# A change to a kernel

A Trainium2 kernel in Tile. Each change is traced through the code before it is run; then its result is given, and at the end why.

## The inputs

From the reference program:

~~~python
D_MODEL = 1024
BATCH = 1
SEQ = 256
DEPTH = 2
CHUNK = 64
N_META = 16
CONV_WIDTH = 31
POOL_WINDOWS = (2, 4, 8, 16)
N_POOL_GROUPS = len(POOL_WINDOWS)
POOL_GROUP = D_MODEL // N_POOL_GROUPS
D_FF = 2816
N_EXPERTS = 8
TOP_K = 2
D_FF_EXPERT = 3584
N_MIX_A = (DEPTH + 1) // 2
N_MIX_B = DEPTH // 2
N_DENSE = (DEPTH + 1) // 2
N_MOE = DEPTH // 2
RMS_EPS = 1e-6
LN_EPS = 1e-5
DEPTH_2 = 1
HEAD_DIM = 64
NSA_HEADS = 8
NSA_KV_GROUPS = 2
NSA_HPG = NSA_HEADS // NSA_KV_GROUPS
NSA_WIDTH = NSA_HEADS * HEAD_DIM
NSA_KV_WIDTH = NSA_KV_GROUPS * HEAD_DIM
CMP_LEN = 32
CMP_STRIDE = 16
CMP_HIDDEN = 2 * HEAD_DIM
SLC_BLOCK = 64
SLC_TOPN = 16
WINDOW = 512
MOBA_HEADS = 8
MOBA_WIDTH = MOBA_HEADS * HEAD_DIM
MOBA_BLOCK = 256
MOBA_TOPK = 3
TOTAL_HEADS = NSA_HEADS + MOBA_HEADS
Q_CHUNK = 32
COL_WIDTHS = (NSA_WIDTH, 6 * NSA_KV_WIDTH, 3 * NSA_HEADS, NSA_WIDTH, 3 * MOBA_WIDTH, MOBA_WIDTH, 2 * D_MODEL)
DEPTH_3 = 1
LRU_W = 256
LRU_BLOCKS = 4
LRU_BLOCK_W = LRU_W // LRU_BLOCKS
def setup_inputs(seed=0):
    out = dict(first_inputs(seed))
    for name, value in second_inputs(seed + 1).items():
        if name != "x":
            out[name + "_2"] = value
    for name, value in third_inputs(seed + 2).items():
        if name != "x":
            out[name + "_3"] = value
    return out
def setup_inputs(seed=0):
    import zlib
    import numpy as np
    out = dict(_drawn_inputs(seed))
    spreads = {}
    factors = {'cmp_pe_k_2': 8.0,
     'norm_mix_g_3': 5.151,
     'lru_ba_3': 26.22,
     'lru_bx_3': 8.0,
     'mlstm_ig_b_3': 64.0,
     'norm_ffn_g_3': 5.549,
     'final_norm_g_3': 7.673}
    for name, (base, spread) in spreads.items():
        noise = np.random.default_rng([zlib.crc32(name.encode()), seed]).standard_normal(out[name].shape)
        drawn = base * np.exp(spread * noise) if base else spread * noise
        out[name] = __import__('jax').numpy.asarray(drawn.astype(out[name].dtype))
    for name, factor in factors.items():
        out[name] = (out[name] * factor).astype(out[name].dtype)
    return out
~~~

## The kernel

This version passes the check below. Parts that the changes do not touch are left out, as marked.

~~~python
# ... lines 1 to 5 stand in the diff
from concourse import mybir
F32 = mybir.dt.float32
F32R = mybir.dt.float32r
I32 = mybir.dt.int32
AF = mybir.ActivationFunctionType
OP = mybir.AluOpType
AX = mybir.AxisListType
PSUM = bass.MemoryType.PSUM
P = 128
D = 1024
KC = D // P
SEQ = 256
NMETA = 16
T0 = SEQ + NMETA
TAPS = 31
FF = 2816
NE = 8
FE = 3584
# ... lines 24 to 31 stand in the diff
class Kit:
    def __init__(self, ctx, tc):
        self.tc, self.nc = tc, tc.nc
        self.rows, self.pre, self.done, self.pieces, self.wide, self.turn = {}, {}, {}, 2, True, 0
        self.const = ctx.enter_context(tc.tile_pool(name="const", bufs=1, reuse_waits="tile"))
        self.bufs, self.order, self.nth = {"raw": 5, "big": 5}, ("raw",), 0
        self.rawp = ctx.enter_context(tc.tile_pool(name="rawp", bufs=1))
        self.hip = ctx.enter_context(tc.tile_pool(name="hip", bufs=3))
        self.lop = ctx.enter_context(tc.tile_pool(name="lop", bufs=2))
        self.ps = ctx.enter_context(tc.tile_pool(name="ps", bufs=1, space=PSUM))
        nc = self.nc
        jp = self.const.tile([P, P], F32, name="jp")
        nc.gpsimd.iota(jp, pattern=[[1, P]], base=0, channel_multiplier=-1,
                       allow_small_or_imprecise_dtypes=True)
        self.ident = self.const.tile([P, P], F32, name="ident")
        nc.vector.tensor_scalar(self.ident, jp, 0.0, None, op0=OP.is_equal)
        self.identr = self.const.tile([P, P], F32R, name="identr")
        nc.vector.tensor_copy(self.identr, self.ident)
        self.upper = self.const.tile([P, P], F32R, name="upper")
        nc.vector.tensor_scalar(self.upper, jp, 0.0, None, op0=OP.is_gt)
        self.jp = jp
        self.slots = self.const.tile([P, 2 * P], F32, name="slots")
        nc.gpsimd.iota(self.slots, pattern=[[1, 2 * P]], base=0, channel_multiplier=0,
                       allow_small_or_imprecise_dtypes=True)
        self.mean_w = self.const.tile([P, P], F32, name="mean_w")
        nc.vector.memset(self.mean_w, 1.0 / D)
        self.ones = self.const.tile([P, P], F32, name="ones")
        nc.vector.memset(self.ones, 1.0)
        self.onesr = self.const.tile([P, P], F32R, name="onesr")
        nc.vector.tensor_copy(self.onesr, self.ones)
        self.eps = self.const.tile([P, 3], F32, name="eps")
        nc.vector.memset(self.eps[:, 2:3], 4e-6)
        nc.vector.memset(self.eps[:, 0:1], 1e-6)
        nc.vector.memset(self.eps[:, 1:2], 1e-5)
    def mm_tile(self, shape, name="mm"):
        self.turn = 1 - self.turn if self.wide else 0
        return self.ps.tile(shape, F32, tag=("mm", "sc")[self.turn], name=name, bufs=2)
    def sc_tile(self, shape, name="sc"):
        return self.ps.tile(shape, F32, tag="sc", name=name, bufs=2)
    def acc_tile(self, shape, name="acc"):
        return self.ps.tile(shape, F32, tag="acc", name=name, bufs=2)
    def tp_tile(self, shape, dt=F32, name="tp"):
        return self.ps.tile(shape, dt, tag="tp", name=name, bufs=2)
    def stream(self, parts, key=None, turn=False):
        if key in self.done:
            return self.done.pop(key)
        raw = self.pre.pop(key, None) if key is not None else None
        return self.parts_of(self.load(parts) if raw is None else raw, turn)
    def load(self, parts):
        nc = self.nc
        if not isinstance(parts, (list, tuple)):
            parts = [parts]
        if parts[0].shape[1] == KC:
            a, n = KC, sum(v.shape[2] for v in parts)
        else:
            a, n = sum(v.shape[1] for v in parts), parts[0].shape[2]
        raw = self.raw_tile([P, a, n], self.order[self.nth % len(self.order)])
        self.nth += 1
        at = 0
        for v in parts:
            if parts[0].shape[1] == KC:
                nc.sync.dma_start(raw[:, :, at:at + v.shape[2]], v)
                at += v.shape[2]
            else:
                nc.sync.dma_start(raw[:, at:at + v.shape[1], :], v)
                at += v.shape[1]
        return raw
    def raw_tile(self, shape, tag="big", name="raw", dt=F32):
        pool = self.more if tag == "more" else self.rawp
        return pool.tile(shape, dt, tag=tag, name=name, bufs=self.bufs[tag])
    def parts_of(self, raw, turn=False):
        nc = self.nc
        _, a, n = raw.shape
        hi = self.hip.tile([P, a, n], F32R, tag="whi", name="whi")
        lo = self.lop.tile([P, a, n], F32R, tag="wlo", name="wlo")
        if turn:
            for y in range(2):
                r, h, l = (t[:, :, y * P:(y + 1) * P].rearrange("p a (x d) -> p a x d", x=2) if t is raw else
                           t.rearrange("p a (x y d) -> p a x y d", x=2, y=2)[:, :, :, y, :]
                           for t in (raw, hi, lo))
                nc.scalar.copy(h, r)
# ... lines 113 to 115 left out
        for k in range(0, a, step):
            ks = slice(k, min(k + step, a))
            nc.scalar.copy(hi[:, ks, :], raw[:, ks, :])
# ... lines 119 to 125 left out
    def split(self, hi, lo, src):
        self.nc.scalar.copy(hi, src)
# ... lines 128 to 133 left out
    def load_rows(self, queue, groups, vr):
        at = 0
        for _, ap in groups:
            for r0 in range(0, ap.shape[0], 16):
                r1 = min(r0 + 16, ap.shape[0])
                queue.dma_start(vr[at + r0:at + r1, 0:ap.shape[1]], ap[r0:r1])
            at += ap.shape[0]
    def load_vectors(self, name, queue, groups, vr, heat=0):
# ... lines 142 to 144 left out
        at = 0
        if any(ap.shape[1] < D for _, ap in groups):
            nc.vector.memset(vr[0:R], 0.0)
        for names, ap in groups:
            for k, n in enumerate(names):
                self.rows[n] = vec, at + k
            at += ap.shape[0]
        if queue:
            self.load_rows(queue, groups, vr)
        tp = self.tp_tile([P, KC, 64])
# ... lines 155 to 167 left out
        self.rows[name] = t, 0
    def add_square(self, pool, ss, x, c, tag="sq", bufs=2, acc=None):
        first = acc is not None and c == 0
        sq = acc if first else pool.tile(list(x.shape), F32, tag=tag, name="sq", bufs=bufs)
# ... lines 172 to 182 left out
    def warm(self, func, after, square=False):
# ... lines 184 to 189 left out
    def heat(self, rhs, n, ps=None):
        ps = self.mm_tile([P, 512], name="heat") if ps is None else ps
# ... lines 192 to 227 left out
        ps = self.tp_tile([P, 2, P])
        self.nc.tensor.matmul(ps, self.ones, d, start=True, stop=True)
# ... lines 230 to 239 left out
        whi, wlo = w
# ... lines 241 to 249 left out
        ps = [self.mm_tile([P, n], name=f"pr{i}") for i in range(2)]
        done = 0
        for whi, wlo in ws:
# ... lines 253 to 267 left out
    def out_rows(self, w, hi, lo, nk, evac):
        ps = [[(self.mm_tile if i else self.acc_tile)([P, 512], name=f"po{i}{h}") for h in range(2)]
# ... lines 270 to 282 left out
def first_dense(K, I, xT, r1, mixed):
    tc, nc = K.tc, K.nc
    with ExitStack() as s0:
# ... lines 286 to 289 left out
        with ExitStack() as s1:
# ... lines 291 to 304 left out
            for c in range(KC):
                tp = (K.tp_tile, K.mm_tile, K.mm_tile, K.acc_tile)[c % 4]([P, T0], name="tx")
# ... lines 307 to 312 left out
                if c % 2:
                    hi_done = nc.scalar.copy(xT[:, c, :], tp)
# ... lines 315 to 323 left out
        with tc.tile_pool(name="conv", bufs=1, reuse_waits="tile") as cv:
            conformer(K, I, cv, uhi, ulo, r)
        r = main.tile([P, T0], F32, name="r2")
        with tc.tile_pool(name="ffn0", bufs=1, reuse_waits="tile") as fp:
# ... lines 328 to 340 left out
            for t in range(4):
# ... lines 342 to 351 left out
                else:
                    K.proj_cols(w, uhi, ulo, T0, ev, tile=K.acc_tile if t == 2 else None)
# ... lines 354 to 366 left out
            for t in range(4):
                pd = [K.acc_tile([P, T0], name=f"pd{j}") for j in range(2)]
# ... lines 369 to 394 left out
def conformer(K, I, cv, uhi, ulo, r):
# ... lines 396 to 407 left out
    def conv_tensor(c, taps=TAPS, between={}):
        pc = K.acc_tile([P, T0])
# ... lines 410 to 458 left out
    ps = K.mm_tile([P, T0])
    for i in half:
        nc.tensor.matmul(ps, K.mean_w, y[:, i, :], start=i == half[0], stop=i == half[-1])
    nc.scalar.activation(m0, ps, AF.Copy, scale=2.0)
# ... lines 463 to 492 left out
    rs = cv.tile([P, T0], F32, tag="up", name="rs", bufs=8)
    for c in range(KC):
        nc.vector.tensor_sub(y[:, c, :], y[:, c, :], dm)
    nc.vector.reciprocal(rs, var)
    for c in range(KC):
        nc.vector.tensor_mul(y[:, c, :], y[:, c, :], rs)
# ... lines 499 to 545 left out
Expert = namedtuple("Expert", "few number key slot comb")
class Moe:
    def __init__(self, K, I, pool, h3T, row, wr, i8, slots):
        self.K, self.I, self.pool, self.row = K, I, pool, row
        tc, nc = K.tc, K.nc
        self.comb = pool.tile([P, 2, NE], F32, name="comb")
        self.slot = pool.tile([P, 2, NE], F32, name="slot")
# ... lines 553 to 561 left out
        for y in range(2):
            nc.vector.tensor_copy(self.iota2[:, y * HALF:(y + 1) * HALF], slots[:, 0:HALF])
# ... lines 564 to 566 left out
        self.by_rank = {n: pool.tile([P, 2, NE - 1], F32, name=f"{n}r") for n in ("slot", "comb")}
        self.order = pool.tile([1, NE - 1], I32, name="order")
        with ExitStack() as s:
# ... lines 570 to 575 left out
            def turned(h, i, ps):
# ... lines 577 to 579 left out
                nc.scalar.copy(self.xhi[:, i, ns], ps)
                nc.scalar.copy(row[:, i, ns], ps)
                nc.gpsimd.tensor_sub(self.xlo[:, i, ns], row[:, i, ns], f(self.xhi[:, i, ns]))
            logits(0, 4)
            turned(0, 0, K.tp_tile([P, 512]))
            logits(4, 6)
            turned(0, 1, K.tp_tile([P, 512]))
# ... lines 587 to 592 left out
            for i in range(2):
                turned(1, i, K.acc_tile([P, 512]))
# ... lines 595 to 602 left out
        K = self.K
# ... lines 604 to 624 left out
        nc.tensor.matmul(pp, K.upper, M, start=True, stop=False)
# ... lines 626 to 634 left out
    def sort(self):
        nc, N = self.K.nc, NE - 1
        t = self.pool.tile([P, N, N], F32, name="sort")
        u = self.pool.tile([P, NE], F32, name="sortu")
        v = self.pool.tile([P, NE], F32, name="sortv")
        i8 = self.i8[:, 0, :]
        rows = lambda x: x[:, :, None].to_broadcast([P, N, N])
        cols = lambda x: x[:, None, :].to_broadcast([P, N, N])
        nc.vector.scalar_tensor_tensor(u, self.cnt, float(NE), i8, op0=OP.mult, op1=OP.subtract)
        nc.vector.tensor_tensor(t, cols(u[:, 1:NE]), rows(u[:, 1:NE]), op=OP.is_lt)
        nc.vector.memset(v[:, 0:1], float(N))
        nc.vector.tensor_reduce(v[:, 1:NE], t, axis=AX.X, op=OP.add)
        nc.vector.tensor_tensor(self.rank, cols(v[:, 1:NE]), rows(i8[:, 0:N]), op=OP.is_equal)
        nc.vector.tensor_tensor(t, self.rank, cols(i8[:, 1:NE]), op=OP.mult)
        nc.vector.tensor_reduce(u[:, 1:NE], t, axis=AX.X, op=OP.add)
        nc.vector.tensor_copy(self.order, u[0:1, 1:NE])
        self.ranked("slot", self.slot)
        nc.vector.tensor_scalar(v, v, float(FEW) - 0.5, None, op0=OP.is_lt)
        nc.vector.tensor_scalar(v, v, float(HALF - P), float(P), op0=OP.mult, op1=OP.add)
        nc.vector.tensor_tensor(self.past, self.slot, v[:, None, :].to_broadcast([P, 2, NE]), op=OP.subtract)
        nc.vector.tensor_sub(v, self.cnt, v)
        nc.vector.tensor_reduce(u[:, 0:1], v, axis=AX.X, op=OP.max)
        nc.vector.tensor_scalar(u[:, 0:1], u[:, 0:1], 0.0, None, op0=OP.max)
        nc.vector.tensor_copy(self.over, u[0:1, 0:1])
    def ranked(self, name, src):
        nc, N = self.K.nc, NE - 1
        t = self.pool.tile([P, N, N], F32, name="sort")
        for i in range(2):
            nc.vector.tensor_tensor(t, self.rank, src[:, i, 1:NE][:, None, :].to_broadcast([P, N, N]), op=OP.mult)
            nc.vector.tensor_reduce(self.by_rank[name][:, i, :], t, axis=AX.X, op=OP.add)
    def combine(self):
        K, nc, m, oh = self.K, self.K.nc, self.m, self.oh
        e, t = self.e, self.t
        nc.vector.tensor_add(self.rms, self.sq[:, :, 0], self.sq[:, :, 1])
        nc.scalar.activation(self.rms, self.rms, AF.Sqrt, bias=K.eps[:, 0:1], scale=1.0 / D)
        nc.vector.reciprocal(self.rms, self.rms)
        nc.vector.tensor_sub(e[:, :, 0], m[:, 1, :], m[:, 0, :])
        nc.vector.tensor_mul(e[:, :, 0], e[:, :, 0], self.rms)
        nc.scalar.activation(e[:, :, 0], e[:, :, 0], AF.Exp)
        nc.vector.tensor_scalar(e[:, :, 2], e[:, :, 0], 1.0, None, op0=OP.add)
        nc.vector.reciprocal(e[:, :, 1], e[:, :, 2])
        nc.vector.tensor_mul(e[:, :, 2], e[:, :, 0], e[:, :, 1])
        nc.vector.tensor_mul(self.comb, oh[0], e[:, :, 1][:, :, None].to_broadcast([P, 2, NE]))
        nc.vector.tensor_mul(t, oh[1], e[:, :, 2][:, :, None].to_broadcast([P, 2, NE]))
        nc.vector.tensor_add(self.comb, self.comb, t)
        self.ranked("comb", self.comb)
    def pair(self, pool, two, base=0, first=False):
        K = self.K
        nc = K.nc
        few = two[1].few
        sel = self.pool.tile([P, 2, 2 * P], F32R, name="sel")
        turned = {}
        gh = pool.tile([P, KC, 2 * P], F32R, name="gh", bufs=1)
        gl = pool.tile([P, KC, 2 * P], F32R, name="gl", bufs=1)
        for i in range(2):
            for j in range(2):
                nc.vector.tensor_scalar(sel[:, i, j * P:(j + 1) * P],
                                        self.iota2 if two[j].few else self.iota[:, base:base + P],
                                        two[j].slot(i), None, op0=OP.is_equal)
        for c in range(KC):
            cs = slice(c * P, (c + 1) * P)
            ps = (K.acc_tile if first and c % 2 else K.tp_tile)([P, 2 * P])
            for src in (self.xhi, self.xlo):
                for i in range(2):
                    nc.tensor.matmul(ps, src[:, i, cs], sel[:, i, :], start=src is self.xhi and i == 0,
                                     stop=src is self.xlo and i == 1)
            if few:
                last = K.gain_split(gh[:, c, 0:P + HALF], None, ps[:, 0:P + HALF], "ffn1", c)
                for at, n, out in ((0, P, gl[:, c, 0:P]), (P, HALF, gh[:, c, P + HALF:])):
                    nc.vector.scalar_tensor_tensor(out, ps[:, at:at + n], K.v("ffn1", c), f(gh[:, c, at:at + n]),
                                                   op0=OP.mult, op1=OP.subtract)
            else:
                last = K.gain_split(gh[:, c, :], gl[:, c, :], ps, "ffn1", c)
        rs = pool.tile([P, 2], F32, name="rs", bufs=2)
        def finish():
            if first:
                with K.tc.issue_after(last.ins):
                    self.combine()
            rp = K.tp_tile([P, 2])
            for j in range(2):
                for i in range(2):
                    nc.tensor.matmul(rp[:, j:j + 1], f(sel[:, i, j * P:(j + 1) * P]), self.rms[:, i:i + 1],
# ... lines 717 to 733 stand in the diff
                      for n in ("moe_w_gate", "moe_w_up", "moe_w_down"))
        e = e if key is None else key
        for b in range(len(BLOCKS) + 1):
            if b < len(BLOCKS):
                at, w = BLOCKS[b]
                n = 2048 // w
                for name, W in (("g", WG), ("u", WU)):
                    for k0 in range(0, KC, n):
                        yield (e, name, b, k0), W[:, k0:k0 + n, at:at + w]
            if b:
                at, w = BLOCKS[b - 1]
                for q0 in range(at // P, (at + w) // P, 2):
                    yield (e, "d", q0), WD[:, q0:q0 + 2, :]
# ... lines 747 to 753 stand in the diff
        views = dict(self.tiles(e.number, e.key))
        def mm(out, hi, lo, whi, wlo, start, stop):
            if e.few:
                nc.tensor.matmul(out, hi, whi, start=start, stop=False)
                nc.tensor.matmul(out, hi, wlo, start=False, stop=stop)
            else:
                K.mm3(out, hi, lo, whi, wlo, start, stop)
        def tile_of(*key):
            key = e.key, *key
            if not self.narrow:
                whi, wlo = K.stream(views[key], key)
                yield 0, whi.shape[1], whi, wlo
                return
            n = views[key].shape[1] // 2
            for k in (0, n):
                part = views[key][:, k:k + n, :]
                raw = K.raw_tile([P, n, part.shape[2]], "more")
                parts = K.raw_tile([P, 2, n, part.shape[2]], "more", name="parts", dt=F32R)
                hi, lo = parts[:, 0], parts[:, 1]
                nc.sync.dma_start(raw, part)
                nc.scalar.copy(hi, raw)
                nc.vector.tensor_sub(lo, raw, f(hi))
                yield k, n, hi, lo
        def run_down(d):
            for b, hh, hl in d:
                for q0 in range(0, 4, 2):
                    for q, h, w in ((at + i, h, (whi[:, i], wlo[:, i])) for at, n, whi, wlo in tile_of("d", b + q0)
                                    for i in range(n) for h in range(2)):
                        k = b + q0 + q
                        qs = slice((q0 + q) * P, (q0 + q + 1) * P)
                        ns = slice(h * 512, (h + 1) * 512)
                        mm(py[h], hh[:, qs], None if e.few else hl[:, qs], w[0][:, ns], w[1][:, ns], k == 0, k == FE // P - 1)
        def gate_up(b):
            start, width = BLOCKS[b]
# ... lines 788 to 793 stand in the diff
                                      for at, m, whi, wlo in tile_of(n, b, k0) for i in range(m)):
# ... lines 795 to 809 stand in the diff
                nc.vector.scalar_tensor_tensor(sg, pgu["u"][h], r, sg, op0=OP.mult, op1=OP.mult)
                sgs.append(sg)
            K.pieces = 1
            sums[b] = sgs
# ... lines 814 to 819 stand in the diff
                    tp = K.tp_tile([P, 2, 4 * HALF])
                    for y in range(2):
                        for q in range(4):
                            nc.tensor.matmul(tp[:, y, q * HALF:(q + 1) * HALF], sgs[h][y][:, q * P:(q + 1) * P],
                                             turned["fold"], start=True, stop=True)
                    st = sgs[h][0][:, 0:4 * HALF]
                    nc.scalar.activation(st, tp[:, 0, :], AF.Silu)
                    nc.vector.tensor_mul(st, st, tp[:, 1, :])
                    hh = pool.tile([P, 512], F32R, name="mhh", bufs=2)
                    hv = hh.rearrange("p (q x s) -> p q x s", q=4, x=2)
                    K.split(hv[:, :, 0, :], hv[:, :, 1, :], st.rearrange("p (q s) -> p q s", q=4))
                    down.append((start // P + 4 * h, hh, None))
                    continue
                tp = K.tp_tile([P, 512])
                for q in range(4):
                    nc.tensor.transpose(tp[:, q * P:(q + 1) * P], sgs[h][:, q * P:(q + 1) * P], K.ident)
                hh = pool.tile([P, 512], F32R, name="mhh", bufs=2)
                hl = pool.tile([P, 512], F32R, name="mhl", bufs=2)
                K.split(hh, hl, tp)
# ... lines 839 to 845 stand in the diff
        def scatter():
            for h in range(2):
                ns = slice(h * 512, (h + 1) * 512)
                yh = pool.tile([P, 512], F32R, tag="mhh", name="yh", bufs=2)
                yl = pool.tile([P, 512], F32R, tag="mhl", name="yl", bufs=2)
                K.split(yh, yl, py[h])
                for i in range(2):
                    ts = slice(i * P, (i + 1) * P)
                    ps = K.tp_tile([P, 512])
                    nc.tensor.matmul(ps, turned["sel"][:, j, ts], yh, start=True, stop=False)
                    nc.tensor.matmul(ps, turned["sel"][:, j, ts], yl, start=False, stop=True)
                    nc.vector.scalar_tensor_tensor(self.row[:, i, ns], ps, e.comb(i),
                                                   self.row[:, i, ns], op0=OP.mult, op1=OP.add)
        return gate_up, turn, down_of
    def run(self, pool):
        self.narrow = False
        numbers = [None] * (NE - 1)
        def expert(q, few):
            return Expert(few, numbers[q], f"r{q}", lambda i: self.by_rank["slot"][:, i, q:q + 1],
                          lambda i: self.by_rank["comb"][:, i, q:q + 1])
        self.sort()
        for q in range(NE - 1):
            numbers[q] = self.K.nc.values_load(self.order[0:1, q:q + 1], engines=(mybir.EngineType.SP,),
                                               min_val=1, max_val=NE - 1)
        turns = [self.fixed(0, self.slot)]
        for q, few in ((0, True), (3, False), (1, True), (4, False), (2, True), (5, False), (6, False)):
            turns.append(expert(q, few))
        self.go(pool, turns, 0, True)
    def fixed(self, e, slot):
        return Expert(False, e, e, lambda i: slot[:, i, e:e + 1], lambda i: self.comb[:, i, e:e + 1])
    def run_past(self, pool):
# ... lines 877 to 906 stand in the diff
    nc.scalar.dma_start(wr, view(I["moe_w_router"][0]))
    for c in range(KC):
        nc.gpsimd.tensor_scalar(wr[:, c, :], wr[:, c, :], K.v("ffn1", c), None, op0=OP.mult)
    i8 = pool.tile([P, 2, NE], F32, name="i8")
    nc.gpsimd.iota(i8, pattern=[[0, 2], [1, NE]], base=0, channel_multiplier=0,
                   allow_small_or_imprecise_dtypes=True)
    return wr, i8
def first_moe(K, I, h3T, row, router, routed, ahead, cap=P):
    tc, nc = K.tc, K.nc
    with ExitStack() as s0:
        pool = s0.enter_context(tc.tile_pool(name="moe", bufs=1, reuse_waits="tile"))
        K.more, K.bufs["more"] = s0.enter_context(tc.tile_pool(name="more", bufs=1, reuse_waits="tile")), 2
        moe = Moe(K, I, pool, h3T, row, *router, K.slots)
        routed()
        K.order, K.nth = TURNS, 0
        with tc.tile_pool(name="moe_a", bufs=1, reuse_waits="tile") as work:
            for n, (key, part) in enumerate(islice(moe.tiles(0), TURNS.index("more"))):
                K.pre[key] = K.load(part)
                if n < 2:
                    K.done[key] = K.parts_of(K.pre.pop(key))
            moe.run(work)
            most = nc.values_load(moe.over[0:1, 0:1], min_val=0, max_val=SEQ)
            ahead()
            with tc.If(most > 0):
                moe.run_past(work)
    K.pieces = 2
def slopes():
    return [float(2.0 ** (-8.0 * i / 16)) for i in range(1, 17)]
def second_loads(I):
    W = view(I["w_in_2"][0])
    return [[W[:, :, 0:128], W[:, :, 256:384]], [W[:, :, 128:256], W[:, :, 384:512]],
            W[:, :, 512:768], [W[:, :, 768:896], W[:, :, 1024:1152]]]
def second_block(K, I, x, rows):
    tc, nc = K.tc, K.nc
    W = view(I["w_in_2"][0])
    sl = slopes()
    with ExitStack() as s0:
        b2 = s0.enter_context(tc.tile_pool(name="b2", bufs=1, reuse_waits="tile"))
        uhi = K.raw_tile([P, KC, SEQ], name="uhi", dt=F32R)
        ulo = K.raw_tile([P, KC, SEQ], name="ulo", dt=F32R)
        first = second_loads(I)
        w = K.stream(first[0], "b20", turn=True)
        K.gain_turn(uhi, ulo, x, "fpre2")
        st = b2.tile([P, 2, 2], F32, name="st")
        g = K.rows["gfin_row"]
        xg = b2.tile([P, 2, D], F32, tag="y0", name="xg")
        for i in range(2):
            nc.vector.tensor_mul(xg[:, i, :], x[:, i, :], g)
        for n, t in enumerate((x, xg)):
            for i in range(2):
                junk = b2.tile([P, D], F32, tag="vr", name="junk")
                nc.scalar.activation(junk, t[:, i, :], AF.Square, scale=D ** -0.5, accum_out=st[:, n, i:i + 1])
        nc.vector.tensor_scalar(st[:, 0], st[:, 0], 1e-6, None, op0=OP.add)
        nc.vector.scalar_tensor_tensor(st[:, 1], st[:, 0], 1e-6, st[:, 1], op0=OP.mult, op1=OP.add)
        nc.scalar.activation(st, st, AF.Sqrt)
        known = nc.vector.reciprocal(st, st)
        s = st[:, 1]
        sb = K.token_row(b2, s, "sb")
        sb8 = b2.tile([P, SEQ], F32, name="sb8")
        nc.vector.tensor_scalar(sb8, sb, HD ** -0.5, None, op0=OP.mult)
        def cols(c0, out, scale, n=2):
            K.proj_cols(K.stream(W[:, :, c0:c0 + n * P]), uhi, ulo, SEQ,
                        lambda j, ps: nc.vector.tensor_mul(out(j), ps, scale))
        qa = b2.tile([P, 4, SEQ], F32, tag="qa", name="qa")
        for t in range(2):
            if t:
                with tc.issue_after(known.ins):
                    w = K.stream(first[1], "b21", turn=True)
            K.proj_cols(w, uhi, ulo, SEQ, lambda j, ps: nc.vector.tensor_mul(qa[:, 2 * t + j, :], ps, sb8))
        kv = b2.tile([P, 2, SEQ], F32, tag="kb", name="kv")
        with tc.issue_after(known.ins):
            w = K.stream(first[2], "b22", turn=True)
        K.proj_cols(w, uhi, ulo, SEQ,
                    lambda j, ps: nc.vector.tensor_mul(kv[:, j, :], ps, sb))
        K.warm(AF.Exp, qa[:, 0, :], square=True)
        kT = b2.tile([P, 2, SEQ], F32, name="kT")
        K.proj_cols(K.stream(first[3], "b23"), uhi, ulo, SEQ,
                    lambda j, ps: nc.vector.tensor_mul(kT[:, j, :], ps, sb))
        for i in range(2):
            nc.vector.tensor_scalar(x[:, i, :], xg[:, i, :], st[:, 0, i:i + 1], None, op0=OP.mult)
        dm = b2.tile([P, 3 * P], F32, name="dm")
        nc.gpsimd.iota(dm[:, P:], pattern=[[-1, SEQ]], base=P, channel_multiplier=1,
                       allow_small_or_imprecise_dtypes=True)
        nc.gpsimd.affine_select(out=dm[:, P:], in_=dm[:, P:], pattern=[[-1, SEQ]], base=P,
# ... lines 991 to 998 left out
        K.wide = False
# ... lines 1000 to 1028 left out
        def nsa(c):
            po = K.acc_tile([P, SEQ], name=f"pa{c}")
# ... lines 1031 to 1058 left out
        for c in range(4):
            po = K.acc_tile([P, SEQ], name=f"pb{c}")
# ... lines 1061 to 1072 left out
        for b, n in enumerate(("w_branch_a_2", "w_branch_b_2")):
# ... lines 1074 to 1087 left out
        K.wide = True
        g = K.row_bcast(rows, I["norm_post_2"][0], "g")
        K.warm(AF.Sqrt, sg[1][:, 0, :], square=True)
        rs = b2.tile([P, 2, 3], F32, name="rso")
        r = b2.tile([P, 2, D], F32, tag="y0", name="r")
        def ev_out(i, h, ps):
            ns = slice(h * 512, (h + 1) * 512)
            junk = b2.tile([P, 512], F32, tag="s", name="junk", bufs=2)
            nc.scalar.activation(junk, ps, AF.Square, accum_out=rs[:, i, h:h + 1])
            nc.vector.tensor_mul(r[:, i, ns], ps, g[:, ns])
            if h:
                nc.vector.tensor_add(rs[:, i, 2:3], rs[:, i, 0:1], rs[:, i, 1:2])
                nc.scalar.activation(rs[:, i, 2:3], rs[:, i, 2:3], AF.Sqrt, bias=K.eps[:, 2:3], scale=1.0 / D)
                nc.vector.reciprocal(rs[:, i, 2:3], rs[:, i, 2:3])
                for h in range(2):
                    ns = slice(h * 512, (h + 1) * 512)
                    K.known = nc.vector.scalar_tensor_tensor(x[:, i, ns], r[:, i, ns], rs[:, i, 2:3], x[:, i, ns],
                                                             op0=OP.mult, op1=OP.add)
        K.out_rows(view(I["w_o_2"][0]), mhi, mlo, KC, ev_out)
def rows_of(K, W, c0, uhi, ulo, evac, n=512):
    step = 2048 // n
    K.proj_rows([K.stream(W[:, k:k + step, c0:c0 + n]) for k in range(0, KC, step)], uhi, ulo, evac)
def compress(K, I, b2, kv, kc, vblk):
# ... lines 1111 to 1114 left out
    for b, n in enumerate("kv"):
# ... lines 1116 to 1122 left out
    tp = K.tp_tile([P, 32])
# ... lines 1124 to 1144 left out
    tp = K.tp_tile([P, 2, 2, 16])
# ... lines 1146 to 1159 left out
    nc.gpsimd.iota(own, pattern=[[16, 2], [32, 4], [1, 16]], base=0, channel_multiplier=-1,
# ... lines 1161 to 1166 left out
def cmp_attention(K, b2, qa, kc, gates, pt, sl):
    nc = K.nc
    dist = b2.tile([P, 2, 15], F32, name="dist")
    nc.gpsimd.iota(dist, pattern=[[P, 2], [-16, 15]], base=-31, channel_multiplier=1,
# ... lines 1171 to 1202 left out
    tp = K.tp_tile([P, 2, P])
# ... lines 1204 to 1206 left out
def attend(K, b2, dm, po, sl, qk, v, gate, start, stop):
# ... lines 1208 to 1211 left out
    for j in range(2):
        q, k = qk(j)
        ps = K.sc_tile([P, 3 * P])
# ... lines 1215 to 1217 left out
    tiles = (slice(0, P), slice(P, 3 * P))
# ... lines 1219 to 1227 left out
    for j in range(2):
        nc.scalar.activation(s[:, j, tiles[0]], s[:, j, tiles[0]], AF.Copy, scale=c[:, 0, j:j + 1])
        nc.vector.tensor_scalar(s[:, j, tiles[1]], s[:, j, tiles[1]], c[:, 1, j:j + 1], None, op0=OP.mult)
        tp = K.tp_tile([P, 3 * P])
# ... lines 1232 to 1234 left out
        (nc.vector.tensor_copy if j else nc.scalar.copy)(pt, tp)
# ... lines 1236 to 1246 left out
def third_mix(K, I, x):
    tc, nc = K.tc, K.nc
    W = view(I["w_in_3"][0])
    with ExitStack() as s0:
# ... lines 1251 to 1268 left out
        for d in (slice(0, P), slice(2 * P, 3 * P)):
            nc.gpsimd.affine_select(out=causal[:, d], in_=causal[:, d], pattern=[[1, P]], base=0,
                                    channel_multiplier=-1, compare_op=OP.is_ge, fill=-BIG)
            nc.gpsimd.affine_select(out=strict[:, d], in_=strict[:, d], pattern=[[1, P]], base=0,
# ... lines 1273 to 1290 left out
        K.wide = False
# ... lines 1292 to 1313 left out
        rows_of(K, W, 2056, uhi, ulo, ev_sv, n=256)
# ... lines 1315 to 1343 left out
        K.wide = True
# ... lines 1345 to 1367 left out
def stick_breaking(K, pool, strict, sqk, sv, y):
# ... lines 1369 to 1374 left out
    for g in range(2):
        for j in range(2):
            hs = slice(j * HD, (j + 1) * HD)
            q, k = sqk[hs, g, :], sqk[hs, 2 + g, :]
            ps = K.sc_tile([P, 3 * P])
# ... lines 1380 to 1385 left out
    po = K.acc_tile([P, 2, SEQ])
    for g in range(2):
        nc.vector.scalar_tensor_tensor(sp[:, g], Z[:, g], 0.0, sp[:, g], op0=OP.max, op1=OP.add)
        ps = K.sc_tile([P, 2, 2 * P])
# ... lines 1390 to 1392 left out
        ps = K.sc_tile([P, 2, P])
# ... lines 1394 to 1401 left out
def mlstm(K, I, pool, causal, qk, gio, mv, mo, y):
    nc = K.nc
    bif = pool.tile([P, 8], F32, name="bif")
    for b, n in enumerate(("mlstm_ig_b_3", "mlstm_fg_b_3")):
# ... lines 1406 to 1409 left out
    nc.vector.tensor_scalar(upto, K.jp, 0.0, None, op0=OP.is_ge)
    tp = K.tp_tile([P, 2, 8])
# ... lines 1412 to 1419 left out
    pf = K.sc_tile([P, 2, 4])
# ... lines 1421 to 1427 left out
    tp = K.tp_tile([4, SEQ])
# ... lines 1429 to 1434 left out
    tp = K.tp_tile([P, 2, 4])
# ... lines 1436 to 1440 left out
    po = [K.acc_tile([P, 4, HD + 1], name=f"pm{i}") for i in range(2)]
# ... lines 1442 to 1444 left out
    for h in range(4):
        pm = K.sc_tile([P, SEQ])
# ... lines 1447 to 1455 left out
        ps = K.sc_tile([P, 3 * P])
# ... lines 1457 to 1475 left out
def rg_lru(K, I, pool, lx, lg, y):
# ... lines 1477 to 1479 left out
    for b, n in enumerate(("lru_wa_3", "lru_wx_3")):
# ... lines 1481 to 1495 left out
    for c in range(2):
        for b, n in enumerate("ri"):
            ps = K.sc_tile([P, SEQ])
# ... lines 1499 to 1554 left out
def body(tc, I, out):
    nc = tc.nc
    with ExitStack() as ctx:
        K = Kit(ctx, tc)
# ... lines 1559 to 1567 left out
        rows = ctx.enter_context(tc.tile_pool(name="rows", bufs=1, reuse_waits="tile"))
        row = rows.tile([P, 2, D], F32, name="row")
        def ahead():
            K.order = ("raw",)
            K.rows["gfin_row"] = K.row_bcast(rows, I["final_norm_g"], "g")
            for k, parts in enumerate(second_loads(I)):
# ... lines 1574 to 1588 left out
def kernel(**inputs):
    import numpy as np
    import concourse.bacc as bacc
    from concourse.bass_utils import run_bass_kernel_spmd
    nc = bacc.Bacc("TRN2", target_bir_lowering=False, num_devices=1)
    arrays, I = {}, {}
# ... lines 1595 to 1597 left out
        I[name] = nc.dram_tensor(f"in_{name}_dram", a.shape, mybir.dt.from_np(a.dtype),
                                 kind="ExternalInput").ap()
# ... lines 1600 to 1604 left out
~~~

## The check

Each version is built for the chip and then run in the instruction-level simulator with its race detector on. The run must end, and the outputs must be finite and agree with the reference within bounds. A version can fail by a data race, a semaphore race, a deadlock, NaN or inf, wrong values, a read of memory that it has not written, or a refusal by the build. The simulator fills memory that was never written with NaN and refuses most reads of bytes that still belong to an earlier tile. Tile gives a tile its slot at its first write; tiles of one tag take their slots in the order in which the code first writes them, while other ready work may be reordered; a deadlock over slots is found when the kernel is built.

## Change 1, to the kernel above

~~~diff
--- before.py
+++ after.py
@@ -1,5 +1,6 @@
 from collections import namedtuple
 from contextlib import ExitStack
+from functools import partial
 from itertools import islice
 import concourse.bass as bass
 import concourse.tile as tile
@@ -24,8 +25,8 @@
 HD = 64
 BIG = 1e30
 TURNS = ("raw", "big") * 5 + ("more",) * 2
-BLOCKS = tuple((at, 512) for at in range(0, 3584, 512))
-HALF, FEW, LATE = 64, 3, 2
+BLOCKS = ((0, 1024), (1024, 1024), (2048, 1024), (3072, 512))
+HALF, FEW = 64, 3
 HEAT0, HEAT1, HEAT2 = 10, 34, 8
 def f(x):
     return x.bitcast(F32)
@@ -717,17 +718,18 @@
                                      start=i == 0, stop=i == 1)
             nc.vector.tensor_copy(rs, rp)
             if few:
-                fold = pool.tile([P, HALF], F32, name="foldr", bufs=1)
+                fold = pool.tile([P, HALF], F32, name="foldr", bufs=2)
                 turned["fold"] = fold
                 nc.vector.tensor_scalar(fold, K.ident[:, 0:HALF], rs[:, 1:2], None, op0=OP.mult)
                 nc.vector.scalar_tensor_tensor(fold, K.ident[:, HALF:P], rs[:, 1:2], fold, op0=OP.mult, op1=OP.add)
+        def turn_selection():
             tp = K.tp_tile([P, 2, SEQ], F32R)
             for j in range(2):
                 for i in range(2):
                     nc.tensor.transpose(tp[:, j, i * P:(i + 1) * P], sel[:, i, j * P:(j + 1) * P], K.identr)
             turned["sel"] = pool.tile([P, 2, SEQ], F32R, name="selT", bufs=1)
             nc.vector.tensor_copy(turned["sel"], f(tp))
-        return gh, gl, turned, rs, finish
+        return gh, gl, turned, rs, finish, turn_selection
     def tiles(self, e, key=None):
         I = self.I
         WG, WU, WD = (I[n][0, bass.ds(e, 1)].rearrange("o (k p) n -> p (o k) n", p=P)
@@ -747,7 +749,7 @@
     def expert(self, pool, e, j, gathered):
         K = self.K
         nc = K.nc
-        gh, gl, turned, rs, finish = gathered
+        gh, gl, turned, rs, finish, turn_selection = gathered
         r = rs[:, j:j + 1]
         js = slice(j * P, (j + 1) * P)
         py, sums, downs = [], {}, {}
@@ -788,6 +790,8 @@
             pgu = {}
             halves = range(width // 512)
             for n in "gu":
+                if n == "u" and b == j == 0:
+                    finish()
                 ps = pgu[n] = [K.mm_tile([P, 512]) for _ in halves]
                 for k0 in range(0, KC, 2048 // width):
                     for k, hi, lo in ((k0 + at + i, whi[:, i, :], wlo[:, i, :])
@@ -795,15 +799,13 @@
                         for h in halves:
                             ns = slice(h * 512, (h + 1) * 512)
                             mm(ps[h], gh[:, k, js], gl[:, k, js], hi[:, ns], lo[:, ns], k == 0, k == KC - 1)
-            if b == j == 0:
-                finish()
             sgs = []
             for h in halves:
                 sg = pool.tile([P, 512], F32, name="msg", bufs=2)
                 if e.few:
                     su = pool.tile([P, 512], F32, tag="mhl", name="msu", bufs=2)
                     nc.scalar.copy(sg, pgu["g"][h])
-                    nc.scalar.copy(su, pgu["u"][h])
+                    nc.vector.tensor_copy(su, pgu["u"][h])
                     sgs.append((sg, su))
                     continue
                 nc.scalar.activation(sg, pgu["g"][h], AF.Silu, scale=r)
@@ -814,6 +816,8 @@
         def turn(b):
             start, width = BLOCKS[b]
             sgs = sums.pop(b)
+            if b == j == 0:
+                turn_selection()
             down = downs[b] = []
             for h in range(width // 512):
                 if e.few:
@@ -839,7 +843,7 @@
                 down.append((start // P + 4 * h, hh, hl))
         def down_of(b):
             if b == 0:
-                py.extend((K.sc_tile if j else K.acc_tile)([P, 512], name=f"py{h}") for h in range(2))
+                py.extend(K.acc_tile([P, 512], name=f"py{h}") for h in range(2))
             run_down(downs.pop(b))
             if b == len(BLOCKS) - 1:
                 scatter()
@@ -877,30 +881,20 @@
         self.narrow = True
         self.go(pool, [self.fixed(e, self.past) for e in range(NE)], 0, False)
     def go(self, pool, turns, base, first):
-        K, N = self.K, len(BLOCKS)
-        K.wide = False
-        gathered = self.pair(pool, turns[0:2], base, first)
-        for n in range(0, len(turns), 2):
-            (gu0, turn0, down0), (gu1, turn1, down1) = (self.expert(pool, turns[n + j], j, gathered) for j in range(2))
-            late = LATE if first and n == 0 else 0
-            for t in range(N + late):
-                if t < N:
-                    gu0(t)
-                if t - late >= 1:
-                    down1(t - late - 1)
-                elif 1 <= t <= late:
-                    down0(t - 1)
-                if t < N:
-                    turn0(t)
-                if 0 <= t - late < N:
-                    gu1(t - late)
-                    if t - late == N - 1 and n + 2 < len(turns):
-                        gathered = self.pair(pool, turns[n + 2:n + 4], base)
-                    if t < N:
-                        down0(t)
-                    turn1(t - late)
-            down1(N - 1)
-        K.wide = True
+        N = len(BLOCKS)
+        gathered, before = None, lambda: None
+        for n, e in enumerate(turns):
+            if n == 0:
+                gathered = self.pair(pool, turns[0:2], base, first)
+            gate_up, turn, down = self.expert(pool, e, n % 2, gathered)
+            for b in range(N):
+                gate_up(b)
+                if b == N - 1 and n % 2 and n + 1 < len(turns):
+                    gathered = self.pair(pool, turns[n + 1:n + 3], base)
+                before()
+                turn(b)
+                before = partial(down, b)
+        before()
 def router_weights(K, I, pool):
     nc = K.nc
     wr = pool.tile([P, KC, NE], F32, name="wr")
~~~

### Trace

1. The diff, in order.
   - Import: `partial` is added.
   - Constants: `BLOCKS` becomes four blocks of widths 1024, 1024, 1024 and 512, and `LATE` goes.
   - `pair`: `foldr` goes to `bufs=2`. The transposes into `tp` and the write of `selT` move from `finish` into a new `turn_selection`, and the returned tuple grows to six.
   - `expert`: unpacks six values.
   - `gate_up`: `finish()` moves between the "g" and "u" passes. `su` (tag "mhl") is copied by VectorE.
   - `turn`: calls `turn_selection()` at `b == j == 0`.
   - `down_of`: both `py` tiles always use tag "acc".
   - `go`: one expert at a time, with the previous block's `down` run between `gate_up` and `turn`. `K.wide` is no longer set False.

2. Do the blocks cover the weights? 1024·3 + 512 = 3584 = FE. For w = 1024, n = 2, so `k0` is 0, 2, 4, 6, and a part is [128, 2, 1024]. For w = 512, n = 4 and a part is [128, 4, 512]. `gate_up` steps `2048 // width`, the same 2 or 4, so its keys match those yielded. In `run_down`, b is `start // P + 4 * h`, giving 0, 4, 8, ..., 24, and q0 is 0 or 2; `tiles` yields q0 in twos from at // P. The keys match, and the final k is 27 = FE // P - 1.

3. PSUM tags in `gate_up`. With `K.wide` True, `mm_tile` alternates between "mm" and "sc". Two halves of "g" and two of "u" make four tiles, two per tag, each with `bufs=2`. The 512-wide block takes one each for "g" and "u". `py` takes the two "acc" slots; the next expert's `py` comes at its `down(0)`, after the previous `scatter` in code order. This closes.

4. Is the new VectorE copy legal? `nc.vector.tensor_copy(su, pgu["u"][h])` reads one fp32 tensor from PSUM and writes SBUF; the Trainium skill's PSUM page lets VectorE read PSUM. Closed.

5. Do `rs`, `fold` and `selT` exist before they are read? `finish()` runs at b = 0 of the j = 0 expert, ahead of `scale=r`. `fold` is set there and first used by the j = 1 expert's `turn`. `turn_selection` runs at `turn(0)` of j = 0, and `selT` is first read in that expert's `scatter`, after `down(3)`. For the second pair, the old `selT` is last read in the n = 1 `scatter`, which is `before()` at n = 2, b = 0, one line ahead of `turn(0)`. Closed. `foldr` grows by 64·4 = 256 bytes per partition, so the space sum is skipped.

6. The order at an expert boundary, from `go`: `gate_up(b)`, then `before()`, then `turn(b)`, with `before = partial(down, b)`. At n = 1, b = 0, `before` is expert 0's `down(3)`. That is the last block, so `down_of` runs `run_down` and then `scatter()`. The turn at n = 1 is `expert(0, True)`, a few expert, because `run` appends `(0, True)` directly after `self.fixed(0, self.slot)`.

7. Tag "mhl" has three users, all `bufs=2`: `su` in `gate_up` for a few expert, `hl` in `turn` for the others, and `yl` in `scatter`. First writes in code order around n = 1, b = 0:
   - expert 0 `turn(2)`: `hl` twice;
   - expert 0 `turn(3)`: `hl` once, width 512;
   - expert 1 `gate_up(0)`, width 1024, halves 0 and 1: `su0`, `su1`;
   - expert 0 `scatter`: `yl` for h = 0, then `yl` for h = 1;
   - expert 1 `turn(0)`: reads `sgs[h][y]`, that is `su0` and `su1`.

   Call the slots X and Y. `turn(2)`'s two `hl` are read by `down(2)`, which runs before `turn(3)`. `hl` of block 3 takes X and `su0` takes Y. `su1` takes X once `down(3)`'s matmuls have read `hl`; those need `py`, `hh`, `hl` and weights, none of which waits on `su1`. Both slots now hold `su0` and `su1`.

8. Question: where does `yl` for h = 0 get a slot? Its first write is in `K.split(yh, yl, py[h])`; the line filling `lo` is left out, but the matmul `turned["sel"][:, j, ts], yl` reads it. It needs `su0` or `su1` released. Their only readers are the fold matmuls in `turn(0)`: `nc.tensor.matmul(tp[:, y, ...], sgs[h][y][...], turned["fold"], ...)`, which come after `before()` in code.

9. Could the scheduler run those fold matmuls ahead of `scatter`? They write `tp = K.tp_tile([P, 2, 4 * HALF])`, tag "tp", `bufs=2`. In code order four `tp` tiles of `scatter` come first (two h, two i). The first two can be opened by their `yh` matmuls, but each is closed only by its `yl` matmul and then released by the `scalar_tensor_tensor` that reads it. So the third `scatter` tile, and hence the fold `tp`, waits on `yl`. The cycle is: `yl` waits for the release of `su0` or `su1`; that waits for the fold matmuls; these wait for a "tp" slot behind `scatter`; `scatter` waits for `yl`.

10. Could `yl` be written before `su1`? Tiles of one tag are first written in code order, and `su1` stands in `gate_up(0)`, before `before()`. That closes this way out. Releasing `su1` alone also needs `turn(0)` (h = 1), so no ordering of the slots helps.

11. Check that the old schedule does not show the same count. There width was 512, so one `su` was alive across `down0(N - 1)`'s `scatter`. The other slot, freed by `hl` after `run_down`, could carry `yl` for h = 0 and then for h = 1. One free slot sufficed; now none remains. The change comes from two halves per block together with `scatter` moved behind the next expert's `gate_up`.

12. Neighbouring tags. "msg" holds two `sg` per block, freed in `turn(b)`; `before()` writes no "msg". "mhh" holds two `hh`; `yh` follows `run_down`, and few experts write `hh` only in `turn`. For non-few experts `gate_up` writes no "mhl", so the crossing into n = 2 is clear, but n = 1 is met first.

13. Weighing: the slot cycle at n = 1, b = 0 follows from code order and two buffers, not from timing, so it holds on every schedule, and slot deadlocks are found at build. No race, wrong value or illegal operand was found ahead of it. The forecast is a deadlock over the "mhl" slots, tied through "tp".

Verdict before the run: it deadlocks (chance of passing: 4 in 100).

### Result

The version deadlocked.

~~~text
DeadlockException: Deadlock detected!
Tile g_22295 (needed by I-22296, InstDMACopy from kernel.py::132) is waiting for a slot of tag 'g' (without tag= or offset=, a tile's tag is its name) of pool 'rows' (bufs=1); all of that tag's slots are held by g_11158.
Tile sel_7463 (needed by I-7466, InstTensorScalarPtr from kernel.py::692) is waiting for a slot of tag 'sel' (without tag= or offset=, a tile's tag is its name) of pool 'moe' (bufs=1); all of that tag's slots are held by sel_5741.
Tile tp_5225 (needed by I-5226, InstMatmult from kernel.py::859) is waiting for a slot of tag 'tp' (without tag= or offset=, a tile's tag is its name) of pool 'ps' (bufs=2); all of that tag's slots are held by tp_5213, tp_5217.
Tile yl_5210 (needed by I-5212, InstTensorTensor from kernel.py::129) is waiting for a slot of tag 'mhl' of pool 'moe_a' (bufs=2); all of that tag's slots are held by msu_5166, msu_5170.
Tile msg_5377 (needed by I-5379, InstTensorCopy from kernel.py::807) is waiting for a slot of tag 'msg' (without tag= or offset=, a tile's tag is its name) of pool 'moe_a' (bufs=2); all of that tag's slots are held by msg_5165, msg_5169.
Tile wlo_5418 (needed by I-5420, InstTensorTensor from kernel.py::120) is waiting for a slot of tag 'wlo' (without tag= or offset=, a tile's tag is its name) of pool 'lop' (bufs=2); all of that tag's slots are held by wlo_5390, wlo_5404.
Tile whi_5431 (needed by I-5433, InstTensorCopy from kernel.py::119) is waiting for a slot of tag 'whi' (without tag= or offset=, a tile's tag is its name) of pool 'hip' (bufs=3); all of that tag's slots are held by whi_5389, whi_5403, whi_5417.
Tile raw_5623 (needed by I-5624, InstDMACopy from kernel.py::97) is waiting for a slot of tag 'raw' (without tag= or offset=, a tile's tag is its name) of pool 'rawp' (bufs=5); all of that tag's slots are held by raw_5415, raw_5473, raw_5501, raw_5531, raw_5559.
[cut]
~~~

## Trying a fix

Steps 7 to 10 found this: yl_5210 waits for an "mhl" slot, both held by msu_5166 and msu_5170, while tp_5225 waits behind tp_5213 and tp_5217. At a few expert's first block, the pending `scatter` must precede both `su` writes; ordering it so needs no third buffer.

~~~diff
--- before.py
+++ after.py
@@ -889,8 +889,11 @@
             gate_up, turn, down = self.expert(pool, e, n % 2, gathered)
             for b in range(N):
+                if b == 0 and e.few:
+                    before()
                 gate_up(b)
                 if b == N - 1 and n % 2 and n + 1 < len(turns):
                     gathered = self.pair(pool, turns[n + 1:n + 3], base)
-                before()
+                if b or not e.few:
+                    before()
                 turn(b)
                 before = partial(down, b)
~~~

Before each few expert, the preceding `down(3)` and both `yl` tiles now precede `su0` and `su1`; `scatter` frees both slots without waiting on them. Each pending `down` still runs once, and no buffer is added. Weight keys do not depend on this order, and `selT` already exists. The remaining risk is a hidden fault in the new interleaving or in space, since left-out lines prevent a full sum. Passing seems more likely than not. Chance of passing: 77 in 100.

The patched version passed the check.

The run confirms that the deadlock is gone; the patched version was not run on a chip. The patch cures the fault and gives up, at the three crossings into few experts, `gate_up(0)` ahead of the pending `down`. "must precede both `su` writes" is too strong: preceding the second write would leave `yl` a slot. A third "mhl" buffer is another place to mend, its space unsummed. No run separates the three crossings.

## Why change 1 failed

The deciding rule is that tiles of one tag are first written in code order, which the statement of the check gives. Tiles written first keep their slots until their last readers run, so they can starve a tile whose first write stands between them and those readers. It becomes a deadlock here because the readers, the fold matmuls, wait for a "tp" slot behind the `scatter` that waits. Before the change each block was 512 wide, so one `su` was alive across the pending `scatter`, and the other slot served both `yl` tiles in turn.

On a chip. The build stops while the instructions are being ordered, so no program exists and nothing reaches a chip.

The trace in hindsight. The forecast was right, by the real cause, and steps 7 to 9 decided it. One sentence is false: step 11 ends by counting `scatter` moved behind the next expert's `gate_up` as part of the change, but the old `go` already ran `gu1` ahead of `down0(N - 1)`; the two halves per block alone took the second slot.

Step 8 leaned on the unprinted line that fills `lo`; the message shows an `InstTensorTensor` as the first write of `yl`, which bears it out. The recount of step 11 holds: in the old first pair, at t = 6, `gu1(4)` left one `su` alive while `down0(6)` ran `scatter`.

Step 12 names only the first crossing into a few expert. The same order recurs at n = 3 and n = 5; the printed part of the message does not report them apart, and the patched version, which reorders all three, passed.

To carry over. When a change makes a stage write more tiles of a shared tag, or moves another user of that tag between those writes and their readers, list the first writes of the tag in code order. Count the live tiles against `bufs`, and check whether their releasing readers wait on the code that needs the slot, for its data or for a slot of another tag behind it.
